# A change to a kernel

A Trainium2 kernel in Tile. Each change is traced through the code before it is run; then its result is given, and at the end why.

## The inputs

From the reference program:

~~~python
D_MODEL = 1024
BATCH = 1
SEQ = 512
DEPTH = 1
HG_HEADS = 8
HG_DK = 128
HG_DV = D_MODEL // HG_HEADS
HG_CHUNK = 32
NSA_HEADS = 8
NSA_GROUPS = 2
NSA_REP = NSA_HEADS // NSA_GROUPS
NSA_DK = 128
NSA_DV = 128
CMP_BLOCK = 32
CMP_STRIDE = 16
CMP_HIDDEN = 128
SLC_BLOCK = 64
SLC_TOPK = 16
WINDOW = 512
Q_BLOCK = 64
FORCE_SCORE = 1e4
REL_BUCKETS = 32
REL_MAX_DIST = 128
N_GROUPS = 4
EXP_PER_GROUP = 8
N_EXPERTS = N_GROUPS * EXP_PER_GROUP
TOPK_IN_GROUP = 2
D_EXPERT = D_MODEL // 2
MOE_BLOCK = 128
ALPHA = (2 * DEPTH) ** 0.25
BETA = (8 * DEPTH) ** -0.25
SPLITS = (HG_HEADS * HG_DK, HG_HEADS * HG_DK, HG_HEADS * HG_DV, HG_HEADS * HG_DV,
          NSA_HEADS * NSA_DK,
          NSA_GROUPS * NSA_DK, NSA_GROUPS * NSA_DV,
          NSA_GROUPS * NSA_DK, NSA_GROUPS * NSA_DV,
          NSA_GROUPS * NSA_DK, NSA_GROUPS * NSA_DV,
          3 * NSA_HEADS, D_MODEL, D_MODEL)
D_IN = sum(SPLITS)
kernel_name = 'hybrid_hgrn2_nsa_hmoe_block'
~~~

The reference program's inputs, by name, type and shape:

~~~text
x: float32 [1, 512, 1024]
c: float32 [1, 1024]
ada_w: float32 [1, 1024, 6144]
ada_b: float32 [1, 6144]
w_in: float32 [1, 1024, 8728]
b_in: float32 [1, 8728]
hg_lb_logits: float32 [2, 1024]
hg_norm_w: float32 [1, 1024]
cmp_pos_k: float32 [1, 32, 128]
cmp_w1_k: float32 [1, 4096, 128]
cmp_b1_k: float32 [1, 128]
cmp_w2_k: float32 [1, 128, 128]
cmp_pos_v: float32 [1, 32, 128]
cmp_w1_v: float32 [1, 4096, 128]
cmp_b1_v: float32 [1, 128]
cmp_w2_v: float32 [1, 128, 128]
rel_bias: float32 [8, 32]
w_br_hg: float32 [1, 1024, 1024]
w_br_nsa: float32 [1, 1024, 1024]
w_out: float32 [1, 1024, 1024]
ln1_g: float32 [1, 1024]
ln1_b: float32 [1, 1024]
router_grp_w: float32 [1, 1024, 4]
router_grp_b: float32 [1, 4]
router_exp_w: float32 [1, 1024, 32]
router_exp_b: float32 [1, 32]
exp_w1: float32 [1, 32, 1024, 512]
exp_w3: float32 [1, 32, 1024, 512]
exp_w2: float32 [1, 32, 512, 1024]
ln2_g: float32 [1, 1024]
ln2_b: float32 [1, 1024]
~~~

## The kernel

This version passes the check below. Parts that the changes do not touch are left out, as marked.

~~~python
import math
from contextlib import ExitStack
import numpy as np
import concourse.bass as bass
import concourse.tile as tile
from concourse import mybir
from concourse.bass import ds
from concourse._compat import with_exitstack
import concourse._compat as _compat
def _warn_once_fixed(msg, *args, **kwargs):
    pass
_compat.warn_once_per_call_stack = _warn_once_fixed
_compat.log.warn_once_per_call_stack = _warn_once_fixed
try:
    import concourse.bass as _b
    _b.log.warn_once_per_call_stack = _warn_once_fixed
except Exception:
    pass
F32 = mybir.dt.float32
F32R = mybir.dt.float32r
BF = mybir.dt.bfloat16
I32 = mybir.dt.int32
U32 = mybir.dt.uint32
AF = mybir.ActivationFunctionType
OP = mybir.AluOpType
AX = mybir.AxisListType
T, D = 512, 1024
NT = T // 128
KT = D // 128
HQ, HF, HI, HG, NQ = 0, 1024, 2048, 3072, 4096
KC, VC, KS, VS, KW, VW, NG, MGH, MGN = 5120, 5376, 5632, 5888, 6144, 6400, 6656, 6680, 7704
D_IN = 8728
NEG = -1e30
ALPHA = 2 ** 0.25
NE, FE = 32, 512
NOV = 20
SCALE = 128 ** -0.5
C_ID, C_TRI, C_IOTA, C_VAL, C_N = 0, 128, 256, 512, 513
# ... lines 39 to 55 left out
LOADS = [4, 4, 4, 4]
LN_D1, LN_D2 = 9000, 4500
MOD_F = 2
MOD_G = 2
SMALL = (8, 9)
PS_B = [0, 0]
SPREAD = [1, 1, 1, 13]
GK = 5
ORDER = [7, 0, 8, 1, 9, 2, 3, 4, 5, 6, 10]
ATT_D0, ATT_D1, ATT_D3 = 2500, [4500, 5000, 6500, 8000], 1300
CLOSE = [(0, "VV"), (2, "AVP"), (3, "AVP"), (1, "VV"), (4, "AVP"), (6, "AVP"), (5, "VV"), (7, "VV")]
class Weave:
    def __init__(self, cap=2):
        self.clk = 0.0
        self.cap = cap
        self.active = []
        self.pending = []
        self.done = set()
    def spawn(self, name, gen):
        self.pending.append((name, gen))
    def background(self, name, gen):
        self.active.append([self.clk, name, gen])
        self.cap += 1
    def fill(self):
        while len(self.active) < self.cap and self.pending:
            name, gen = self.pending.pop(0)
            self.active.append([self.clk, name, gen])
    def step(self, s):
        try:
            d = next(s[2])
            s[0] = self.clk + (d or 0.0)
        except StopIteration:
            self.active.remove(s)
            self.done.add(s[1])
            if s[1] == "late":
                self.cap -= 1
    def poll(self):
        while True:
            self.fill()
            ready = [s for s in self.active if s[0] <= self.clk]
            if not ready:
                return
            self.step(ready[0])
    def upto(self, name, there):
        while not there() and name not in self.done:
            while all(s[1] != name for s in self.active):
                name_, gen = self.pending.pop(0)
                self.active.append([self.clk, name_, gen])
            s = next(s for s in self.active if s[1] == name)
            self.clk = max(self.clk, s[0])
            self.step(s)
    def drain(self, names=None):
        while True:
            self.fill()
            left = {s[1] for s in self.active} | {n for n, _ in self.pending}
            if not left or (names is not None and not left & set(names)):
                return
            s = min(self.active, key=lambda x: x[0])
            self.clk = max(self.clk, s[0])
            self.step(s)
@with_exitstack
def hybrid_kernel(ctx, tc, a, out, dbg=None, stop=None):
    nc = tc.nc
    dbg = dbg or {}
    def probe(name, ap):
        if name in dbg:
            nc.gpsimd.dma_start(dbg[name], ap)
    ctx.enter_context(tc.manual_schedule())
    cp = ctx.enter_context(tc.tile_pool(name="cp", bufs=1))
    big = ctx.enter_context(tc.tile_pool(name="big", bufs=1))
    pp = ctx.enter_context(tc.tile_pool(name="pp", bufs=1, space=bass.MemoryType.PSUM))
    dr = ctx.enter_context(tc.tile_pool(name="dr", bufs=1, space=bass.MemoryType.DRAM))
    W = Weave()
    def Q(name, dt=F32):
        return big.tile([128, 1024], dt, name=name, tag="Q", bufs=36)
    def S(name, dt=F32):
        return big.tile([128, 512], dt, name=name, tag="S", bufs=24)
    def PS(name):
        return pp.tile([128, 512], F32, name=name, tag="ps", bufs=8)
    def small(name, w, dt=F32, bufs=2, tag=None):
        return cp.tile([128, w], dt, name=name, tag=tag or name, bufs=bufs)
    V, A, P_, PE = nc.vector, nc.scalar, nc.gpsimd, nc.tensor
# ... lines 138 to 151 left out
    def tr(o, i, idn):
        W.clk += 107
        PE.transpose(o, i, idn)
# ... lines 155 to 161 left out
    cst = cp.tile([128, C_N], F32, name="cst")
    A.dma_start(cst, a["cst"])
    A.preload_act_table_set("natural_log_exp_and_others")
    rows = S("rows")[:, 0:128]
    P_.dma_start(rows[0:52, :], a["b_in"][0, 0:6656].rearrange("(r p) -> r p", p=128))
# ... lines 167 to 180 left out
    ones = cp.tile([128, 128], F32, name="ones")
    V.memset(ones, 1.0)
    eps = cp.tile([128, 2], F32, name="eps")
# ... lines 184 to 198 left out
    def sigmoid(dst, src, nbias):
        A.activation(dst, src, AF.Exp, bias=nbias, scale=-1.0)
        A.activation(dst, dst, AF.Ln, bias=1.0)
        A.activation(dst, dst, AF.Exp, scale=-1.0)
# ... lines 203 to 207 left out
        def __init__(self, view, c0, n=256, kt=KT, raw=False, early=False):
            self.view, self.c0, self.n, self.kt, self.raw, self.early = view, c0, n, kt, raw, early
            self.kp = {128: 8, 256: 4, 280: 2}[n]
            self.np = kt // self.kp
            self.w, self.h, self.l = [], [], []
        def fetch1(self):
            kp, n, j = self.kp, self.n, len(self.w)
            w = Q("wst")[:, :kp * n].rearrange("p (k n) -> p k n", k=kp)
            nc.sync.dma_start(w, self.view[:, j * kp:(j + 1) * kp, self.c0:self.c0 + n])
            self.w.append(w)
        def fetch(self):
            while len(self.w) < self.np:
                self.fetch1()
        def split1(self, sub=None):
            kp, n, j = self.kp, self.n, len(self.h)
            wh = Q("wh", F32R)[:, :kp * n].rearrange("p (k n) -> p k n", k=kp)
            wl = Q("wl", F32R)[:, :kp * n].rearrange("p (k n) -> p k n", k=kp)
            if self.early:
                P_.tensor_mul(self.w[j], self.w[j], g1b[:, None, self.c0:self.c0 + n].to_broadcast([128, kp, n]))
            A.activation(wh, self.w[j], AF.Copy)
            (sub or V).tensor_sub(wl, self.w[j], wh.bitcast(F32))
            self.h.append(wh)
            self.l.append(wl)
        def split(self):
            while len(self.h) < self.np and not self.raw:
                self.split1()
        def H(self, k, c, m):
            return self.h[k // self.kp][:, k % self.kp, c:c + m]
        def L(self, k, c, m):
            return self.l[k // self.kp][:, k % self.kp, c:c + m]
    def three_k(ps, lh, ll, rh, rl, k, kt=KT):
        for j, (l, r) in enumerate(((lh, rh), (lh, rl), (ll, rh))):
            mm(ps, l(k), r(k), start=k == 0 and j == 0, stop=k == kt - 1 and j == 2)
    def proj_T(b, c, ps, sh=None, sl=None, ks=range(KT)):
        for k in ks:
            three_k(ps, lambda k: b.H(k, c, 128), lambda k: b.L(k, c, 128), sh or hh, sl or hl, k)
            if k % 2 == 1:
                yield
    def proj_tok(b, ps, i, sh=None, sl=None, n=None):
        sh, sl, n = sh or hh, sl or hl, n or b.n
        for k in range(KT):
            three_k(ps, lambda k: sh(k)[:, i * 128:(i + 1) * 128], lambda k: sl(k)[:, i * 128:(i + 1) * 128],
                    lambda k: b.H(k, 0, n), lambda k: b.L(k, 0, n), k)
            if k % 4 == 3:
                yield
    g1b = None
    def halves(name):
        q = [Q(name, F32R).rearrange("p (k t) -> p k t", k=2) for _ in range(4)]
        return lambda k: q[k // 2][:, k % 2, :]
# ... lines 257 to 275 left out
        for i, (b, body, pre) in enumerate(jobs):
# ... lines 277 to 291 left out
    def ada_fetch(c):
        t = []
        for s in range(2):
            u = []
            for j in range(2):
                w = Q("adaw").rearrange("p (k n) -> p k n", k=4)
                nc.sync.dma_start(w, ada[:, 4 * j:4 * j + 4, s * 1024 + c * 256:s * 1024 + (c + 1) * 256])
                u.append(w)
            t.append(u)
        adw.append(t)
# ... lines 302 to 314 left out
    cT = cp.tile([128, KT], F32, name="cT")
    ce = small("ce", KT, bufs=1)
    modb = cp.tile([128, 2, 8], F32, name="modb")
    def c_silu():
        sigmoid(ce, prow[:, 16:24], 0.0)
        V.tensor_mul(cT, ce, prow[:, 16:24])
        V.tensor_copy(modb[:, 0, :], prow[:, 0:8])
        V.tensor_scalar(modb[:, 1, :], prow[:, 8:16], 1.0, None, op0=OP.add)
    xT = [Q("xT").rearrange("p (k t) -> p k t", k=2) for _ in range(4)]
    stats = {}
    def x_norm(i):
        mv, rs = stats[i]
        V.scalar_tensor_tensor(rs[:, 1:2], mv[:, 0:1], -1.0, rs[:, 0:1], op0=OP.mult, op1=OP.mult)
        A.activation(xt[i], xt[i], AF.Identity, bias=rs[:, 1:2], scale=rs[:, 0:1])
    def x_transposed(i):
        for k4 in range(2):
            pt = PS("pxT")
            for k in range(4):
                tr(pt[:, k * 128:(k + 1) * 128], xt[i][:, (4 * k4 + k) * 128:(4 * k4 + k + 1) * 128], ident)
            src = pt.rearrange("p (k t) -> p k t", k=4)
            V.tensor_copy(xT[2 * k4][:, :, i * 128:(i + 1) * 128], src[:, 0:2])
            A.activation(xT[2 * k4 + 1][:, :, i * 128:(i + 1) * 128], src[:, 2:4], AF.Copy)
# ... lines 337 to 346 left out
    colT = cp.tile([128, 94], F32, name="colT")
    V.tensor_copy(colT, prow2[:, :94])
    b1k, b1v = colT[:, 92:93], colT[:, 93:94]
    ncolT = cp.tile([128, 68], F32, name="ncolT")
    V.tensor_scalar(ncolT, colT[:, :68], -1.0, None, op0=OP.mult)
    def bcol(off):
        j = off // 128 if off < 6656 else 52 + (off - MGH) // 128
        return colT[:, j:j + 1]
    def nbcol(off):
        j = off // 128 if off < 6656 else 52 + (off - MGH) // 128
        return ncolT[:, j:j + 1]
    hh = halves("hh")
    hl = halves("hl")
    modc = cp.tile([128, 2, 8], F32, name="modc")
# ... lines 361 to 366 left out
    def modulation(c):
        for k in range(4):
            for s in range(2):
                for j in range(2):
                    r = 64 * s + 32 * j
                    mm(pg[r:r + 32, 0:256], cT[:, 4 * j + k:4 * j + k + 1].to_broadcast([128, 32]), adw[c][s][j][:, k, :],
                       k == 0, k == 3, pos=(0, r))
        V.tensor_copy(mrow, pg[:, 0:256])
# ... lines 375 to 406 left out
    lb = cp.tile([128, 8], F32, name="lb")
    omlb = cp.tile([128, 8], F32, name="omlb")
    nomlb = cp.tile([128, 8], F32, name="nomlb")
# ... lines 410 to 420 left out
    mod_d = dr.tile([1, 4096], F32, name="mod_d")
# ... lines 422 to 446 left out
    ext_d = dr.tile([8, 640], F32, name="ext_d")
    ext2_d = dr.tile([8, 128, 640], F32, name="ext2_d")
# ... lines 449 to 457 left out
        def bkc(c, n, rows):
            j, o = divmod(c, 512)
            return bk[j][0:rows, o:o + n]
# ... lines 461 to 472 left out
    kcmp = cp.tile([128, 2, 32], F32, name="kcmp")
    V.memset(kcmp[:, :, 31:32], 0.0)
    vcmp = cp.tile([96, 2, 128], F32R, name="vcmp")
# ... lines 476 to 531 left out
    def key_out(ps, col, g, b):
        t = S("kf")
        V.tensor_scalar(t, ps, bcol(col + g * 128), None, op0=OP.add)
        s_ = slice(b * 512, (b + 1) * 512)
        o = g * 256 + b * 128
        A.activation(kTh[g][:, s_], t, AF.Copy)
        V.tensor_sub(kTl[g][:, s_], t, kTh[g][:, s_].bitcast(F32))
        A.activation(k0h[:, o:o + 128], kTh[g][:, b * 512:b * 512 + 128].bitcast(F32), AF.Copy)
        V.tensor_copy(k0l[:, o:o + 128], kTl[g][:, b * 512:b * 512 + 128].bitcast(F32))
# ... lines 541 to 545 left out
    def kw_job(b):
        for g in range(2):
            ps = PS("pk2")
            yield from proj_T(b, g * 128, ps)
            key_out(ps, KW, g, 1)
    vh = [Q("vth", F32R).rearrange("p (i d) -> p i d", i=NT) for _ in range(2)]
    vl = [Q("vtl", F32R).rearrange("p (i d) -> p i d", i=NT) for _ in range(2)]
    gts = cp.tile([128, NT, 24], F32, name="gts")
    def row_bias(col, n, name="hib"):
        bb = small(name, 280, bufs=1)
        P_.dma_start(bb[:, :n], a["b_in"][0:1, col:col + n].to_broadcast([128, n]))
        return bb
    def vs_job(col, q):
        def body(b):
            bb = row_bias(col, b.n)
            for i in range(NT):
                ps = PS("pvs")[:, :b.n]
                yield from proj_tok(b, ps, i)
                t = S("vf")
                V.tensor_add(t[:, :b.n], ps, bb[:, :b.n])
                A.activation(vh[q][:, i, :], t[:, 0:256], AF.Copy)
                V.tensor_sub(vl[q][:, i, :], t[:, 0:256], vh[q][:, i, :].bitcast(F32))
                if b.n > 256:
                    sigmoid(gts[:, i, :], t[:, 256:280], 0.0)
# ... lines 570 to 597 left out
    on = [Q("on").rearrange("p (k t) -> p k t", k=2) for _ in range(4)]
# ... lines 599 to 691 left out
    def hi_job(p):
        def body(b):
            bb = row_bias(HI + p * 256, 256)
            q = Q("v").rearrange("p (i d) -> p i d", i=NT)
            vpair[p] = q
            for i in range(NT):
                ps = PS("pv")[:, 0:256]
                yield from proj_tok(b, ps, i)
                V.tensor_add(q[:, i, :], ps, bb[:, 0:256])
        return body
    def sig_job(p, off, store):
        def body(b):
            for j in range(2):
                h = 2 * p + j
                ps = PS("psg")
                yield from proj_T(b, j * 128, ps)
                t = S("sg")
                sigmoid(t, ps, nbcol(off + h * 128))
                store[h] = t
                if off == HF:
                    hgrn_gates(h)
        return body
    def q_job(p):
        def body(b):
            for j in range(2):
                h = 2 * p + j
                ps = PS("pq")
                yield from proj_T(b, j * 128, ps)
                t = S("qin")
                V.scalar_tensor_tensor(t, ps, bcol(HQ + h * 128), gates[h][0], op0=OP.add, op1=OP.mult)
                pqs[h] = t
                W.spawn(f"hg{p}", hgrn(h))
        return body
    def c4(t):
        return t.rearrange("p (i c j) -> p i c j", i=NT, c=4)
    def bc32(f):
        return f.rearrange("p i c -> p (i c)").rearrange("p (n o) -> p n o", o=1).to_broadcast([128, 16, 32])
    def c16(t):
        return t.rearrange("p (n j) -> p n j", j=32)
# ... lines 731 to 734 left out
        A.activation(lf, sig, AF.Ln, bias=lb[:, h:h + 1], scale=omlb[:, h:h + 1])
# ... lines 736 to 741 left out
        A.activation(bb, bb, AF.Exp, scale=-1.0)
# ... lines 743 to 809 left out
        A.activation(ss, ss, AF.Ln, bias=eps[:, 1:2], scale=1.0 / 128)
        A.activation(ss, ss, AF.Exp, scale=-0.5)
# ... lines 812 to 830 left out
    def on_split(hp):
        th, tl = Q("onh", F32R).rearrange("p (k t) -> p k t", k=2), Q("onl", F32R).rearrange("p (k t) -> p k t", k=2)
        A.activation(th, on[hp], AF.Copy)
        V.tensor_sub(tl, on[hp], th.bitcast(F32))
        onq[hp] = (th, tl)
        for j in range(2):
            probe(f"on{2 * hp + j}", on[hp][:, j, :])
        return
        yield
    def row_bc(name, ap):
        r = Q(name)
        P_.dma_start(r, ap.to_broadcast([128, 1024]))
        return r
    sm2 = cp.tile([128, 2, 8], F32, name="sm2")
    br = cp.tile([128, 36], F32, name="br")
    sel36 = cp.tile([128, 36], F32, name="sel36")
    V.tensor_add(sel36, ident[:, 0:36], ident[:, 64:100])
    l1g = l1b = wr = bfs = None
    def prep():
# ... lines 850 to 864 left out
        V.scalar_tensor_tensor(g1b, g1b, 1.0, gb, op0=OP.add, op1=OP.add)
# ... lines 866 to 869 left out
        V.tensor_tensor(wsv, wr, sm2[:, 0, :].rearrange("p (k o) -> p k o", o=1).to_broadcast([128, 8, 36]), op=OP.mult)
        V.tensor_reduce(wsh[:, 288:324].rearrange("p (n o) -> p n o", o=1), wsv.rearrange("p k n -> p n k"), axis=AX.X, op=OP.add)
        V.tensor_tensor(wr, wr, sm2[:, 1, :].rearrange("p (k o) -> p k o", o=1).to_broadcast([128, 8, 36]), op=OP.mult)
        V.memset(pk0[:, 288:320], 0.0)
# ... lines 874 to 886 left out
    def pair_jobs(p):
        return [(Block(wview, HI + p * 256), hi_job(p), None),
                (Block(wview, HF + p * 256), sig_job(p, HF, sigs), None),
                (Block(wview, HG + p * 256), sig_job(p, HG, sgs), None),
                (Block(wview, HQ + p * 256), q_job(p), None)]
    def spawn_job(f):
        def body(b):
            f()
            yield
        return (None, body, None)
# ... lines 897 to 904 left out
    def gate_job(off, ft0):
        def body(b):
            for j in range(2):
                ps = PS("pmg")
                yield from proj_T(b, j * 128, ps)
                t = S("sgm")
                sigmoid(t, ps, nbcol(off + (ft0 + j) * 128))
                sgm[off, ft0 + j] = t
        return body
# ... lines 914 to 942 left out
    def x_rows(i):
        zs[i] = Q("z")
        l1st[i] = small("l1st", 24)
        A.dma_start(zs[i], x2[i * 128:(i + 1) * 128, :])
    def out_piece(b, i, q, width):
        z, o = zs[i], q * 256 % width
        if o == 0:
            out_ps[i] = PS("pyo")[:, 0:width]
        py = out_ps[i]
        yield from proj_tok(b, py[:, o:o + 256], i, mh, ml)
        if o + 256 == width:
            s_ = slice(q * 256 + 256 - width, q * 256 + 256)
            j = q * 256 // width
            V.scalar_tensor_tensor(z[:, s_], z[:, s_], ALPHA, py, op0=OP.mult, op1=OP.add)
            V.bn_stats(l1st[i][:, 6 * j:6 * j + 6], z[:, s_])
    out_ps = {}
# ... lines 959 to 973 left out
    gi = cp.tile([128, NT, 8], U32, name="gi")
    ei = cp.tile([128, NT, 8], U32, name="ei")
# ... lines 976 to 979 left out
    ef = cp.tile([128, 2, NT], F32, name="ef")
    pos = cp.tile([128, 2, NT], F32, name="pos")
    acc, xhh, xhl = [], [], []
    prk = PS("prk")
    lk = cp.tile([128, 7, 2, NT], F32, name="lk")
    capt, bst, far, ob, oslots, slots, slots0 = (lk[:, j] for j in range(7))
    hots0 = [S("pm", F32R).rearrange("p (i s) -> p i s", i=2) for _ in range(2)]
    pgx0, stage = [], {i: 0 for i in range(NT)}
    def gather_first(tiles, ks=range(8)):
        if not pgx0:
            pgx0.extend(PS("pgx").rearrange("p (k s) -> p k s", k=2) for _ in range(4))
        for k in ks:
            for i in tiles:
                for j, x in enumerate((xhh, xhl)):
                    mm(pgx0[k // 2][:, k % 2, :], x[i][:, k * 128:(k + 1) * 128], hots0[i // 2][:, i % 2, :],
                       i == 0 and j == 0 and k % 2 == 0, i == NT - 1 and j == 1 and k % 2 == 1)
    def ln(i, z, st):
# ... lines 997 to 1034 left out
        A.activation(ac, z, AF.Copy, scale=ALPHA)
# ... lines 1036 to 1071 left out
        V.tensor_tensor(t2, oh2[:, :, i, :], o[:, None, :].to_broadcast([128, 2, 32]), op=OP.mult)
        V.tensor_reduce(pos[:, :, i:i + 1], t2, axis=AX.X, op=OP.add)
        f_, s0 = far[:, :, i], slots0[:, :, i]
        V.tensor_scalar(f_, pos[:, :, i], 64.0, 1e5, op0=OP.is_ge, op1=OP.mult)
# ... lines 1076 to 1080 left out
    def expert_rows(name, e):
        if isinstance(e, int):
            return a[name][0, e].rearrange("(p k) n -> p (k n)", p=128)
        return a[name][0][ds(e, 1)].rearrange("e (p k) n -> p (e k n)", p=128)
# ... lines 1085 to 1148 left out
    cw = cp.tile([128, 2, NT], F32, name="cw")
# ... lines 1150 to 1154 left out
    def rel_to(src, off):
        rel = small("rel", 8, bufs=4).rearrange("p (c i) -> p c i", c=2)
        V.tensor_scalar(rel, src, off, None, op0=OP.subtract)
        return rel
    def one_hots(rels):
        pm_ = [S("pm", F32R).rearrange("p (i s) -> p i s", i=2) for _ in range(2)]
        for i in range(NT):
            for j, rel in enumerate(rels):
                o = pm_[i // 2][:, i % 2, j * 128:(j + 1) * 128]
                te = small("te", 128)
                V.tensor_scalar(te, iota[:, 0:128], rel[:, 0, i:i + 1], None, op0=OP.is_equal)
                V.scalar_tensor_tensor(o, iota[:, 0:128], rel[:, 1, i:i + 1], te, op0=OP.is_equal, op1=OP.add)
        return pm_, len(rels)
    def gather(ph_):
# ... lines 1169 to 1179 left out
        return xe
    V.tensor_reduce(gs, eg, axis=AX.X, op=OP.add)
    V.tensor_scalar(den, dd, 1.0, None, op0=OP.add)
    V.tensor_mul(den, den, gs)
# ... lines 1184 to 1188 left out
    ovf = cp.tile([128, 64], F32, name="ovf")
    ovi = cp.tile([128, 64], I32, name="ovi")
    def rank_experts():
# ... lines 1192 to 1200 left out
        V.tensor_tensor(big2, key[:, None, :].to_broadcast([128, 32, 32]),
                        key.rearrange("p (e o) -> p e o", o=1).to_broadcast([128, 32, 32]), op=OP.is_gt)
        V.tensor_reduce(rk.rearrange("p (e o) -> p e o", o=1), big2, axis=AX.X, op=OP.add)
        V.tensor_tensor(big2, rk[:, None, :].to_broadcast([128, 32, 32]),
                        iota[:, 0:32].rearrange("p (e o) -> p e o", o=1).to_broadcast([128, 32, 32]), op=OP.is_equal)
        V.tensor_tensor(big2, big2, iota[:, None, 0:32].to_broadcast([128, 32, 32]), op=OP.mult)
        V.tensor_reduce(ovf[:, 0:32].rearrange("p (j o) -> p j o", o=1), big2, axis=AX.X, op=OP.add)
        V.tensor_copy(ovi[:, 0:32], ovf[:, 0:32])
        return srt
    def place_experts(srt):
        key, rk, base, cap_, t6, cnt, need, incl, st0, t5 = (srt[:, 32 * j:32 * j + 32] for j in range(10))
        t1 = S("t1")[:, :256].rearrange("p (c i e) -> p c i e", c=2, i=NT)
        def look(dst, table):
            V.tensor_tensor(t1, oh2, table[:, None, None, :].to_broadcast([128, 2, NT, 32]), op=OP.mult)
            V.tensor_reduce(dst.rearrange("p c (i o) -> p c i o", o=1), t1, axis=AX.X, op=OP.add)
        V.tensor_scalar(cap_, rk, 2.0, 64.0, op0=OP.is_lt, op1=OP.mult)
        V.tensor_scalar(t6, rk, 12.0, 32.0, op0=OP.is_lt, op1=OP.mult)
        V.tensor_add(cap_, cap_, t6)
        V.tensor_scalar(t6, rk, 28.0, 32.0, op0=OP.is_ge, op1=OP.mult)
        V.scalar_tensor_tensor(cap_, cap_, 32.0, t6, op0=OP.add, op1=OP.add)
        V.tensor_scalar(base, rk, 64.0, 128.0, op0=OP.mult, op1=OP.add)
        V.scalar_tensor_tensor(base, rk, 128.0, base, op0=OP.mult, op1=OP.min)
        V.tensor_scalar(t6, rk, 32.0, 512.0, op0=OP.mult, op1=OP.add)
        V.tensor_tensor(base, base, t6, op=OP.min)
        look(bst, base)
        look(capt, cap_)
        V.tensor_tensor(far, pos, capt, op=OP.is_ge)
        V.tensor_add(slots, bst, pos)
        V.scalar_tensor_tensor(slots, far, 1e5, slots, op0=OP.mult, op1=OP.add)
        probe("slots", slots)
        V.tensor_sub(t5, cnt, cap_)
        V.tensor_scalar(need, t5, 0.0, None, op0=OP.is_gt)
# ... lines 1233 to 1237 left out
        V.scalar_tensor_tensor(oslots, ob, 128.0, pos, op0=OP.mult, op1=OP.add)
# ... lines 1239 to 1244 left out
        V.tensor_copy(ovf[:, 32:33], incl[:, 31:32])
        V.tensor_reduce(ovf[:, 33:33 + NOV].rearrange("p (j o) -> p j o", o=1), le, axis=AX.X, op=OP.add)
        V.tensor_copy(ovi[:, 32:33 + NOV], ovf[:, 32:33 + NOV])
    def weighted(rel):
        pw = S("pw").rearrange("p (i s) -> p i s", i=NT)
        tw = S("tw").rearrange("p (i s) -> p i s", i=NT)
        for i in range(NT):
            V.tensor_scalar(pw[:, i, :], iota[:, 0:128], rel[:, 0, i:i + 1], cw[:, 0, i:i + 1], op0=OP.is_equal, op1=OP.mult)
            V.tensor_scalar(tw[:, i, :], iota[:, 0:128], rel[:, 1, i:i + 1], cw[:, 1, i:i + 1], op0=OP.is_equal, op1=OP.mult)
        V.tensor_add(pw, pw, tw)
        return pw
    def unit_mm(ps, lhs, n0, ws, rhs, nk):
        m = 128 // len(ws)
        for k in range(nk):
            for x in range(len(ws)):
                mm(ps[m * x:m * x + m, :], lhs(k)[:, n0 + m * x:n0 + m * x + m], rhs(ws[x], k), k == 0, k == nk - 1,
                   pos=(0, m * x) if m < 128 else None)
    def k1(w, k):
        t = w[k // 2]
        return t[k % 2] if isinstance(t, list) else t[:, (k % 2) * 512:(k % 2 + 1) * 512]
    def up(xe, n0, ws, rhs=k1, mid=None):
        lhs = lambda k: xe[k // 2][:, k % 2, :]
        p1 = PS("p1")
        unit_mm(p1, lhs, n0, ws["exp_w1"], rhs, 8)
        s1 = S("s1")
        A.activation(s1, p1, AF.Silu)
        if mid:
            mid()
        p3 = PS("p3")
        unit_mm(p3, lhs, n0, ws["exp_w3"], rhs, 8)
        V.tensor_mul(s1, s1, p3)
        return s1
    def down_lhs(act, pw):
        at_ = PS("pat")
        for ft in range(4):
            tr(at_[:, ft * 128:(ft + 1) * 128], act.rearrange("p (q f) -> p f q", f=4)[:, ft, :], ident)
        aT = S("aT").rearrange("p (f s) -> p f s", f=4)
        A.activation(aT, at_.rearrange("p (f s) -> p f s", f=4), AF.Copy)
        ptw = PS("ptw")
        for i in range(NT):
            tr(ptw[:, i * 128:(i + 1) * 128], pw[:, i, :], ident)
        cs_ = small("cs", 1)
        pT = S("pT", F32R)
        A.activation(act, ptw, AF.Copy, accum_out=cs_)
        V.tensor_scalar(pT, ptw, 0.0, None, op0=OP.not_equal)
        return aT, pT, cs_
    def weighted_halves(py, cs_, c0, n):
        y = S("y")[:, 0:n]
        V.scalar_tensor_tensor(y, py, cs_, g2b[c0 // 512][:, c0 % 512:c0 % 512 + n], op0=OP.mult, op1=OP.mult)
        yh, yl = S("yh", F32R)[:, 0:n], S("yl", F32R)[:, 0:n]
        A.activation(yh, y, AF.Copy)
        V.tensor_sub(yl, y, yh.bitcast(F32))
        return yh, yl
    def down(act, ws, pw, rhs=k1, mid=None):
        aT, pT, cs_ = down_lhs(act, pw)
        if mid:
            mid()
        pys = [PS("py") for _ in range(2)]
        m = 128 // len(ws["exp_w2"])
        for k in range(4):
            for half in range(2):
                for x, w in enumerate(ws["exp_w2"]):
                    mm(pys[half][m * x:m * x + m, :], aT[:, k, m * x:m * x + m], rhs(w, 2 * k + half), k == 0, k == 3,
                       pos=(0, m * x) if m < 128 else None)
        ys = [weighted_halves(pys[half], cs_, half * 512, 512) for half in range(2)]
        return pT, ys
    def combine(pT, ys):
        for i in range(NT):
            for half in range(2):
                yh, yl = ys[half]
                pc_ = PS("pcb")
                mm(pc_, pT[:, i * 128:(i + 1) * 128], yh, True, False)
                mm(pc_, pT[:, i * 128:(i + 1) * 128], yl, False, True)
                s_ = slice(half * 512, (half + 1) * 512)
                V.tensor_add(acc[i][:, s_], acc[i][:, s_], pc_)
    def ev(r):
        return nc.sync.value_load(ovi[0:1, r:r + 1], min_val=0, max_val=NE - 1)
    def overflow():
        ocnt = cp.tile([128, 1], F32, name="ocnt")
        V.memset(ocnt, 0.0)
        nonlocal S
        s_ring, half = S, {}
        def s_loop(name, dt=F32):
            if name not in ("ow", "xe", "pm"):
                return s_ring(name, dt)
            if name in half:
                return half.pop(name)
            q = Q(name, dt)
            half[name] = q[:, 512:1024]
            return q[:, 0:512]
        S = s_loop
        with tc.For_i(0, nblk, 1) as jb:
            ex = nc.sync.value_load(ovi[0:1, ds(jb + 33, 1)], min_val=0, max_val=NE - 1)
            rel = rel_to(oslots, ocnt)
            V.tensor_scalar(ocnt, ocnt, 128.0, None, op0=OP.add)
            pw = weighted(rel)
            xe = gather(one_hots([rel]))
            ow = [S("ow") for _ in range(2)]
            def stream(name):
                def get(k):
                    w = ow[k % 2]
                    nc.sync.dma_start(w, expert_rows(name, ex)[:, k * 512:(k + 1) * 512])
                    return w
                return get
            act = up(xe, 0, {n: [stream(n)] for n in ("exp_w1", "exp_w3")}, lambda w, k: w(k))
            combine(*down(act, {"exp_w2": [stream("exp_w2")]}, pw, lambda w, h: w(h)))
            for i in range(NT):
                V.tensor_reduce(sums[:, i, 0:3], acc[i][:, 0:768].rearrange("p (q n) -> p q n", q=3), axis=AX.X, op=OP.add)
                squares(i, 0)
        S = s_ring
    hots = None
    units = [-2, -1] + ORDER
    todo, nblk, srt = [], None, None
    ws = w_first
    for n, u in enumerate(units):
        pw = weighted(rels.pop(u))
        if n == 0:
            srt = rank_experts()
        if n == 4:
            nblk = nc.values_load_multi_w_load_instructions(
                ovi[0:1, 32:33], min_val=0, max_val=NOV - 1,
                skip_runtime_bounds_check_because="a sum of fewer blocks than NOV")[1][0]
        def add_up():
            while todo:
                combine(*todo.pop(0))
        last = n + 1 == len(units)
        act = up(xe, (n % 2) * 128, ws, mid=add_up if last else None)
        if last:
            break
        v_ = units[n + 1]
        if v_ < 0:
            es = (2, 3)
        elif v_ < 2:
            es = (ev(v_),)
        elif v_ < 7:
            es = (ev(2 * v_ - 2), ev(2 * v_ - 1))
        else:
            es = tuple(ev(4 * v_ - 16 + x) for x in range(4))
        w_now, quarters = ws, n + 2 == len(units)
        ws = load_unit(es, quarters=quarters)
        if n > 1:
            add_up()
        nxt = units[n + 1:n + 3] if n % 2 == 1 else []
        def to_come():
            nonlocal hots
            if n == 0:
                place_experts(srt)
            if nxt:
                for x in nxt:
                    rels[x] = rel_to(slots, 128.0 * x)
                hots = one_hots([rels[x] for x in nxt])
        todo.append(down(act, w_now, pw, mid=to_come))
        if nxt:
            xe = gather(hots)
    w_now = ws
    l2g = row_bc("l2g", a["ln2_g"])
    l2b = row_bc("l2b", a["ln2_b"])
    aT, pT, cs_ = down_lhs(act, pw)
    l3 = cp.tile([128, NT, 6], F32, name="l3")
    sums = cp.tile([128, NT, 4], F32, name="sums")
    sqs = cp.tile([128, NT, 2], F32, name="sqs")
    sq = S("sq")
    nsh = cp.tile([128, NT], F32, name="nsh")
    def squares(i, half):
        A.activation(sq, acc[i][:, half * 512:(half + 1) * 512], AF.Square, bias=nsh[:, i:i + 1],
                     accum_out=sqs[:, i, half:half + 1])
    def quarter_up(q):
        py = PS("py")[:, 0:256]
        m = 128 // len(w_now["exp_w2"])
        for k in range(4):
            for x, w in enumerate(w_now["exp_w2"]):
                t = w[q][:, k * 256:(k + 1) * 256] if q > 1 else w[k // 2][:, k % 2 * 512 + q * 256:k % 2 * 512 + q * 256 + 256]
                mm(py[m * x:m * x + m, :], aT[:, k, m * x:m * x + m], t, k == 0, k == 3,
                   pos=(0, m * x) if m < 128 else None)
        return py
    def quarter_add(q, y, i):
        pc_ = PS("pcb")[:, 0:256]
        for j, t in enumerate(y):
            mm(pc_, pT[:, i * 128:(i + 1) * 128], t, j == 0, j == 1)
        z = acc[i][:, q * 256:(q + 1) * 256]
        V.tensor_tensor_reduce(out=z, in0=z, in1=pc_, scale=1.0, scalar=0.0, op0=OP.add, op1=OP.add,
                               accum_out=sums[:, i, q:q + 1])
    def norm_scales(t2):
        V.scalar_tensor_tensor(l3[:, t2, 1], sqs[:, t2, 1], 1.0 / D, l3[:, t2, 5], op0=OP.mult, op1=OP.add)
        A.activation(l3[:, t2, 2], l3[:, t2, 1], AF.Ln, bias=eps[:, 0:1])
        A.activation(l3[:, t2, 2], l3[:, t2, 2], AF.Exp, scale=-0.5)
        V.scalar_tensor_tensor(l3[:, t2, 3], l3[:, t2, 0], -1.0, l3[:, t2, 2], op0=OP.mult, op1=OP.mult)
    def close(i, half, how):
        s_ = slice(half * 512, (half + 1) * 512)
        z = acc[i][:, s_]
        if how == "VV":
            V.scalar_tensor_tensor(z, z, l3[:, i, 0:1], l2g[:, s_], op0=OP.subtract, op1=OP.mult)
            V.scalar_tensor_tensor(z, z, l3[:, i, 2:3], l2b[:, s_], op0=OP.mult, op1=OP.add)
        else:
            A.activation(z, z, AF.Identity, bias=l3[:, i, 3:4], scale=l3[:, i, 2:3])
            (V if how[1] == "V" else P_).tensor_mul(z, z, l2g[:, s_])
            (V if how[2] == "V" else P_).tensor_add(z, z, l2b[:, s_])
        nc.sync.dma_start(out[0, i * 128:(i + 1) * 128, s_], z)
    def quarter_y(q, py):
        return weighted_halves(py, cs_, q * 256, 256)
    py = quarter_up(0)
    y = quarter_y(0, py)
    py = quarter_up(1)
    for q in range(3):
        if q == 2:
            squares(0, 0)
            squares(1, 0)
        y, y_ = quarter_y(q + 1, py), y
        for i in range(NT):
            quarter_add(q, y_, i)
        if q < 2:
            py = quarter_up(q + 2)
        if q == 0:
            V.tensor_scalar(nsh, sums[:, :, 0], -1.0 / 256, None, op0=OP.mult)
    squares(2, 0)
    squares(3, 0)
    overflow()
    A.preload_act_table_set("natural_log_exp_and_others")
    V.tensor_reduce(l3[:, :, 4:5], sums[:, :, 0:3], axis=AX.X, op=OP.add)
    for i in range(NT):
        quarter_add(3, y, i)
    V.tensor_add(l3[:, :, 0], sums[:, :, 3], l3[:, :, 4])
    V.scalar_tensor_tensor(l3[:, :, 2], l3[:, :, 0], 1.0 / D, nsh, op0=OP.mult, op1=OP.add)
    V.tensor_mul(l3[:, :, 2], l3[:, :, 2], l3[:, :, 2])
    V.scalar_tensor_tensor(l3[:, :, 5], sqs[:, :, 0], 1.0 / D, l3[:, :, 2], op0=OP.mult, op1=OP.subtract)
    V.tensor_scalar(l3[:, :, 0], l3[:, :, 0], 1.0 / D, None, op0=OP.mult)
    for i in (0, 1):
        squares(i, 1)
    norm_scales(slice(0, 2))
    for i in (2, 3):
        squares(i, 1)
    for j, (piece, how) in enumerate(CLOSE):
        if j == 1:
            norm_scales(slice(2, 4))
        close(piece // 2, piece % 2, how)
_INS = ['x', 'c', 'ada_w', 'ada_b', 'w_in', 'b_in', 'hg_lb_logits', 'hg_norm_w',
        'cmp_pos_k', 'cmp_w1_k', 'cmp_b1_k', 'cmp_w2_k', 'cmp_pos_v', 'cmp_w1_v', 'cmp_b1_v', 'cmp_w2_v',
        'rel_bias', 'w_br_hg', 'w_br_nsa', 'w_out', 'ln1_g', 'ln1_b',
        'router_grp_w', 'router_grp_b', 'router_exp_w', 'router_exp_b',
        'exp_w1', 'exp_w3', 'exp_w2', 'ln2_g', 'ln2_b']
def kernel(**inputs):
    import numpy as _np
    import concourse.bacc as _bacc
    import concourse.tile as _tile
    from concourse import mybir as _mybir
    from concourse.bass_utils import run_bass_kernel_spmd as _run
    nc = _bacc.Bacc("TRN2", target_bir_lowering=False, num_devices=1)
    arrays, args = {}, {}
    for name, x in [(n, inputs[n]) for n in _INS] + list(const_arrays().items()):
        x = _np.ascontiguousarray(x)
        arrays[f"in_{name}_dram"] = x
        args[name] = nc.dram_tensor(f"in_{name}_dram", x.shape, _mybir.dt.from_np(x.dtype), kind="ExternalInput").ap()
    out = nc.dram_tensor("out_0_dram", (1, T, D), F32, kind="ExternalOutput").ap()
    with _tile.TileContext(nc) as tc:
        hybrid_kernel(tc, args, out)
    r = _run(nc, [arrays], core_ids=[0])
    return r.results[0]["out_0_dram"]
~~~

## The check

Each version is built for the chip and then run in the instruction-level simulator with its race detector on. The run must end, and the outputs must be finite and agree with the reference within bounds. A version can fail by a data race, a semaphore race, a deadlock, NaN or inf, wrong values, a read of memory that it has not written, or a refusal by the build. The simulator fills memory that was never written with NaN and refuses most reads of bytes that still belong to an earlier tile. Tile gives a tile its slot at its first write; tiles of one tag take their slots in the order in which the code first writes them, while other ready work may be reordered; a deadlock over slots is found when the kernel is built.

## Change 1, to the kernel above

~~~diff
--- before.py
+++ after.py
@@ -1442,27 +1442,20 @@
         nc.sync.dma_start(out[0, i * 128:(i + 1) * 128, s_], z)
     def quarter_y(q, py):
         return weighted_halves(py, cs_, q * 256, 256)
-    py = quarter_up(0)
-    y = quarter_y(0, py)
-    py = quarter_up(1)
-    for q in range(3):
+    for q in range(4):
+        py = quarter_up(q)
+        if q == 3:
+            overflow()
+            A.preload_act_table_set("natural_log_exp_and_others")
+            V.tensor_reduce(l3[:, :, 4:5], sums[:, :, 0:3], axis=AX.X, op=OP.add)
+        y = quarter_y(q, py)
         if q == 2:
-            squares(0, 0)
-            squares(1, 0)
-        y, y_ = quarter_y(q + 1, py), y
+            for i in range(NT):
+                squares(i, 0)
         for i in range(NT):
-            quarter_add(q, y_, i)
-        if q < 2:
-            py = quarter_up(q + 2)
+            quarter_add(q, y, i)
         if q == 0:
             V.tensor_scalar(nsh, sums[:, :, 0], -1.0 / 256, None, op0=OP.mult)
-    squares(2, 0)
-    squares(3, 0)
-    overflow()
-    A.preload_act_table_set("natural_log_exp_and_others")
-    V.tensor_reduce(l3[:, :, 4:5], sums[:, :, 0:3], axis=AX.X, op=OP.add)
-    for i in range(NT):
-        quarter_add(3, y, i)
     V.tensor_add(l3[:, :, 0], sums[:, :, 3], l3[:, :, 4])
     V.scalar_tensor_tensor(l3[:, :, 2], l3[:, :, 0], 1.0 / D, nsh, op0=OP.mult, op1=OP.add)
     V.tensor_mul(l3[:, :, 2], l3[:, :, 2], l3[:, :, 2])
~~~

### Trace

1. Hunk by hunk.
- The prologue `py = quarter_up(0)`, `y = quarter_y(0, py)`, `py = quarter_up(1)` goes. It touched tag "ps" (py) and tag "S" (y, yh, yl).
- `for q in range(3)` becomes `range(4)`, and each trip runs quarter_up, quarter_y and quarter_add for its own q. Index q reaches `w[q]`, columns `q * 256` and `sums[:, i, q:q + 1]`.
- `overflow()`, the table preload and the `l3[:, :, 4:5]` reduction move into trip 3, between `quarter_up(3)` and `quarter_y(3, py)`.
- All four `squares(i, 0)` now sit in trip 2, before the adds. They touch sq, sqs, nsh and acc columns 0 to 511.
- The trailing squares, overflow, preload, reduction and quarter-3 adds are removed from after the loop.

2. The trips by hand.
- Trip 0: py0 is written, y0 is built from it, four pcb tiles follow, acc columns 0:256 and sums[.., 0] are updated, then `nsh` is formed.
- Trip 1: the same for columns 256:512 and sums[.., 1].
- Trip 2: py2 and y2, then squares for i = 0..3, then columns 512:768 and sums[.., 2].
- Trip 3: py3, overflow, preload, l3 slot 4, y3, columns 768:1024 and sums[.., 3].

Each quarter is computed and added exactly once.

3. Do the squares see finished data? `squares(i, 0)` reads `acc[i][:, 0:512]`, complete after trips 0 and 1, with bias `nsh[:, i:i + 1]`, written at the end of trip 0. Trip 2's adds touch 512:768 only. All of `sqs[:, :, 0]` is therefore written before overflow even when nblk is 0. Inside overflow `squares(i, 0)` runs again after `combine`, replacing the sums with ones over the updated acc. The old code had the same relation, so the values agree.

4. Are sums right around overflow? Its body reduces `acc[i][:, 0:768]` into `sums[:, i, 0:3]`, which needs quarters 0 to 2 already added; trip 2 did so. `combine` also adds overflow rows to 768:1024. Quarter 3 is added afterwards by `quarter_add(3)`, whose `accum_out` sums the whole result into slot 3. The l3 slot-4 reduction follows overflow, so it takes the final three sums. It is printed before `V.tensor_add(l3[:, :, 0], sums[:, :, 3], l3[:, :, 4])`. Closed by those lines.

5. What is newly live across the dynamic loop? Formerly yh and yl of quarter 3 crossed it. Now py3 (tag "ps", 8 bufs) and `cs_` (tag "cs", 2 bufs) do. pT and acc crossed it already.

6. Can the cs tag block? `small("cs", 1)` has bufs=2. The outer `cs_` holds one slot until `quarter_y(3, py)`. The loop body calls `down` once, so `down_lhs` traces one cs tile, read by its two `weighted_halves` calls and then free. One held plus one needed is two. Is the name overwritten? `down` binds `aT, pT, cs_` as its own locals, so the outer `cs_`, which `quarter_y` closes over, keeps its tile. It fits, without a spare slot.

7. Can the ps tag block? py3 holds one of eight banks, leaving seven. The body's printed PSUM tiles are p1, p3, pat, ptw, two py and eight pcb, the last each consumed by its own `V.tensor_add`. The gather lines are partly left out; the printed sibling `gather_first` uses four banks. If `gather` takes four banks as well, those plus p1 and p3 make six even if nothing were freed early. Later, pat and ptw are read by the copies before the down product needs more, and pys are read before pcb. No tile in the printed body needs a later one to be written before it can be released, so none waits on py3's bank, provided a freed slot may be taken out of rotation.

8. Is it a strict rotation instead? About fourteen printed "ps" tiles follow py3 in the body, so the ninth would meet py3's bank while its reader is after the loop: a deadlock. The unchanged pT tests this. After pT, the old code first writes twelve S tiles for four quarters, one sq, and eleven in the body (pw, tw, s1, aT, pT, and three for each of two halves). That is 24, the bufs of S, so under rotation the last would fall on pT's slot, which `quarter_add(3, y, i)` reads after the loop. That version builds. Slots are thus taken from whatever is free, which is also how Tile's allocator is defined. The deadlock suspicion closes on that count.

9. Is py3 safe in its bank? The Trainium skill's PSUM page says a `first_mm` clears bits, not data, and only in its own 2 KiB bank and quadrants; py3's group ended with `k == 3` before overflow. PS tiles are [128, 512] F32, one full bank each, so body tiles in other banks neither clear nor collide with it. Each expert's column tile writes its own output partitions, and all 128 rows of py3 are written before the loop. VectorE's read `V.scalar_tensor_tensor(y, py, cs_, g2b...)` takes one PSUM tensor, py, with the scalar and g2b not in PSUM tiles of tag "ps" as far as printed; the operand kinds are the same as for quarters 0 to 2. Ordering the read after PE's write is Tile's tracked dependency, as for any tile.

10. Is `g2b` still held? The loop body itself reads it through `weighted_halves`, so it was live to the loop's end already; its lifetime grows by one read. Nothing printed writes it in or after overflow.

11. Is S the right allocator for y3? `S = s_loop` holds during overflow and `S = s_ring` restores it before return, so y, yh and yl come from the S ring. S pressure inside the loop drops by two tiles, since yh and yl of quarter 3 are no longer held. No space total grows, since tags and bufs are unchanged.

12. Are aT and w_now read in time? `quarter_up(3)` reads `aT` and `w[3]` before overflow, as the old `quarter_up(3)` did. The body's Q requests follow those reads. `load_unit`, which supplies the quarters, is partly left out, but `t = w[q]` uses the same indices.

13. Are activation tables right? The up stage in overflow uses Silu. Afterwards the preload precedes `quarter_y(3)`, whose ScalarE work is Copy, which the Trainium skill's ScalarE page lists among the filler functions in every set. The later Ln and Exp in `norm_scales` follow the same preload. No wrong set arises.

14. Weighing. The change undoes a software pipeline and computes the same sums in the same dependency order. The riskiest new access is py3 read by `quarter_y(3, py)` after the dynamic loop; it closes on `pp.tile(..., tag="ps", bufs=8)` with at most seven other banks needed, and the cs tag closes on exactly two slots. Remaining doubt sits in the unseen gather lines and in holding a PSUM tile over the loop. The forecast is that the version passes.

Verdict before the run: it passes the check (chance of passing: 88 in 100).

### Result

The version deadlocked.

~~~text
DeadlockException: Deadlock detected!
Tile pgx_10988 (needed by I-10939, BassTileLoopBlock from kernel.py::1336) is waiting for a slot of tag 'ps' of pool 'pp' (bufs=8); only 1 of that tag's slots is held (by py_10920), but this control-flow block can't start until as many are free as its body uses.
If the tiles on a line above must be live at the same time, raise bufs= for their tag or give some of them another tag.
  line 1491, in kernel: with _tile.TileContext(nc) as tc:
~~~

## Trying a fix

The message says that the loop block I-10939 cannot start until as many "ps" slots are free as its body uses. Tile pgx_10988 waits for one of the 8, and only one slot is held, by py_10920. So the body needs all eight. In trip 3 the change puts `overflow()` between `py = quarter_up(q)` and `y = quarter_y(q, py)`. That quarter's `py` is written before the loop and last read after it, so seven slots remain, and under this kernel's `tc.manual_schedule()` neither side can move. Step 7's count of reuse inside the body does not cover the block's reservation at its start. A repair has to read `py` before `overflow()`. `bufs` cannot grow, since eight full-bank tiles fill PSUM. Moving `quarter_y` up keeps the single loop over four quarters.

~~~diff
--- before.py
+++ after.py
@@ -1445,9 +1445,9 @@
     for q in range(4):
         py = quarter_up(q)
+        y = quarter_y(q, py)
         if q == 3:
             overflow()
             A.preload_act_table_set("natural_log_exp_and_others")
             V.tensor_reduce(l3[:, :, 4:5], sums[:, :, 0:3], axis=AX.X, op=OP.add)
-        y = quarter_y(q, py)
         if q == 2:
             for i in range(NT):
~~~

With `quarter_y(3, py)` ahead of `overflow()`, the bank of `py` and the slot of the outer `cs_` are free before the block starts. In exchange `yh` and `yl` of quarter 3 stay in tag "S" across it, beside `pT` and `sq`. The version before the change held exactly these there and built, so the S count is no larger. Values depend on nothing that overflow alters. The remaining risk is a second fault in the reordered squares and adds. Chance of passing: 95 in 100.

The patched version passed the check.

The two runs together show that quarter 3's `py` could not stay held across the loop, and that the reordered squares and adds pass; the patched version was not run on a chip. The patch cures the fault. It gives up the placing of `quarter_y(3, py)` after `overflow()`, so yh and yl of quarter 3 cross the loop again, and it keeps the single loop over four quarters. Reading `py` before `overflow()` was not the only possible repair, as the section above has it: running `quarter_up(3)` after `overflow()` would also keep `py` out of the loop's span, with `aT` and the weights of quarter 3 held across it instead. That was not run.

## Why change 1 failed

The deciding rule is in the message: where the tiles of a tag held at its start are not used in its body, a control-flow block starts only when as many slots of that tag are free as its whole body uses, whatever the body would free on its way. Before the change, `y, y_ = quarter_y(q + 1, py), y` at q == 2 read quarter 3's py ahead of `overflow()`, so no such py crossed the loop.

On a chip. The build stops while the instructions are being ordered, so no program exists and nothing reaches a chip.

The trace in hindsight. Step 5 found the right place: py3 newly crosses the dynamic loop. Step 7 then went wrong with "none waits on py3's bank, provided a freed slot may be taken out of rotation". It took the body's tiles to claim banks one at a time, so that seven free banks would serve. That was not tested for a `tc.For_i` block, which takes its need as a whole before starting. Step 7's own list of 14 tiles, without pgx, already exceeded eight, so the body could claim every slot of the tag.

Step 8 asked the right question about deadlock but tested only rotation against free choice. Its S count of 24 rules out rotation for S, yet says nothing of a block that needs every "ps" slot free. Its "the ninth would meet py3's bank" is also off by one: with eight slots in rotation, the eighth "ps" tile after py3 would meet it. Step 14's "at most seven other banks needed" therefore had no support.

The cs count in step 6 is not contradicted: one held and one needed, of two. The patched version no longer depends on it.

To carry over. When a change puts a dynamic Tile loop or another control-flow block between a tile's write and its last read, and its body uses none of the tiles of that tag held at the block's entry, count the slots of that tag held at the block's entry plus those the whole body uses (never more than `bufs`, however many tiles it writes), and compare the sum with `bufs`, since the block then starts only when all it uses are free.
